# A change to a kernel

A Trainium2 kernel in raw Bass for eight cores. Each change is traced through the code before it is run; then its result is given, and at the end why.

## The inputs

From the reference program:

~~~python
D_MODEL = 1024
BATCH = 8
SEQ = 8192
DEPTH = 1
DEC_BATCH = 16
DEC_SEQ = 32
PAST_LEN = 2048
CHUNK = 64
SGU_CHUNK = 128
N_SGU_HEADS = 4
SGU_WIDTH = D_MODEL // 2
SGU_HEAD_DIM = SGU_WIDTH // N_SGU_HEADS
N_CONV_GROUPS = 4
CONV_WIDTH = D_MODEL // 2
CONV_K = 3
MIX_WIDTH = SGU_WIDTH + CONV_WIDTH
IN_PROJ = 2 * SGU_WIDTH + 3 * CONV_WIDTH
N_MEM = 256
N_MEM_HEADS = 4
MEM_HEAD_DIM = D_MODEL // N_MEM_HEADS
D_FF = -(-8 * D_MODEL // (3 * 256)) * 256
ALPHA = (2.0 * DEPTH) ** 0.25
BETA = (8.0 * DEPTH) ** -0.25
LN_EPS = 1e-5
kernel_name = 'hybrid_sgu_shortconv_memxattn_step'
def setup_inputs(seed: int = 0) -> dict:
    key = jax.random.key(seed)
    ks = iter(jax.random.split(key, 40))
    nrm = lambda shape, scale: jax.random.normal(next(ks), shape, jnp.float32) * scale
    gain = lambda shape: 1.0 + nrm(shape, 0.01)
    L = DEPTH
    return {
        'x_prompt': nrm((BATCH, SEQ, D_MODEL), 1.0),
        'x_sample': nrm((DEC_BATCH, DEC_SEQ, D_MODEL), 1.0),
        'cache_mem_k': nrm((L, DEC_BATCH, N_MEM, N_MEM_HEADS, MEM_HEAD_DIM), 1.0),
        'cache_mem_v': nrm((L, DEC_BATCH, N_MEM, N_MEM_HEADS, MEM_HEAD_DIM), BETA),
        'state_conv': nrm((L, DEC_BATCH, CONV_K - 1, CONV_WIDTH), 1.0),
        'mem_prompt': nrm((BATCH, N_MEM, D_MODEL), 1.0),
        'w_in': nrm((L, D_MODEL, IN_PROJ), D_MODEL ** -0.5),
        'sgu_ln_g': gain((L, N_SGU_HEADS, SGU_HEAD_DIM)),
        'sgu_ln_b': nrm((L, N_SGU_HEADS, SGU_HEAD_DIM), 0.01),
        'w_s': nrm((L, N_SGU_HEADS, SGU_CHUNK, SGU_CHUNK), SGU_CHUNK ** -0.5),
        'b_s': gain((L, N_SGU_HEADS, SGU_CHUNK)),
        'w_conv': nrm((L, CONV_K, CONV_WIDTH), CONV_K ** -0.5),
        'w_out': nrm((L, MIX_WIDTH, D_MODEL), BETA * MIX_WIDTH ** -0.5),
        'ln_mix_g': gain((L, D_MODEL)),
        'ln_mix_b': nrm((L, D_MODEL), 0.01),
        'w_q': nrm((L, D_MODEL, D_MODEL), D_MODEL ** -0.5),
        'w_mem_k': nrm((L, D_MODEL, D_MODEL), D_MODEL ** -0.5),
        'w_mem_v': nrm((L, D_MODEL, D_MODEL), BETA * D_MODEL ** -0.5),
        'w_mem_o': nrm((L, D_MODEL, D_MODEL), BETA * D_MODEL ** -0.5),
        'ln_mem_g': gain((L, D_MODEL)),
        'ln_mem_b': nrm((L, D_MODEL), 0.01),
        'w_gate': nrm((L, D_MODEL, D_FF), D_MODEL ** -0.5),
        'w_up': nrm((L, D_MODEL, D_FF), D_MODEL ** -0.5),
        'w_down': nrm((L, D_FF, D_MODEL), BETA * D_FF ** -0.5),
        'ln_ffn_g': gain((L, D_MODEL)),
        'ln_ffn_b': nrm((L, D_MODEL), 0.01),
    }
~~~

## The kernel

This version passes the check below. Parts that the changes do not touch are left out, as marked.

~~~python
import contextlib
import numpy as np
import concourse.bass as bass
import concourse.mybir as mybir
from concourse.bass_utils import run_bass_kernel_spmd
F32 = mybir.dt.float32
BF16 = mybir.dt.bfloat16
FP16 = mybir.dt.float16
AF = mybir.ActivationFunctionType
ALU = mybir.AluOpType
AX = mybir.AxisListType
D = 1024
DFF = 2816
ALPHA = 2.0 ** 0.25
EPS = 1e-5
ROOT = 0.5 ** 0.5
NCORES = 8
SEVEN = (1, 2, 6, 7, 5, 3, 4)
PLACE = {i: k for k, i in enumerate(SEVEN)}
# ... lines 20 to 27 stand in the diff
    def __init__(self):
        self.now = None
        self.source = {}
        self.awaits = {}
    def enter(self, engine, stg):
        self.now = (engine, stg)
    def signalled(self, event):
        if self.now is not None:
            self.source[event] = self.now
            self.awaits.setdefault(self.now, set())
    def awaited(self, event):
        if self.now is not None:
            self.awaits.setdefault(self.now, set()).add(event)
class Sig:
# ... lines 42 to 49 left out
    def up(self, *key):
        assert key not in self.count, key
        self.n += self.step
        self.count[key] = self.n
        self.journal.signalled((self.name, key))
        return self.sem, self.step
    def at(self, *key):
        self.journal.awaited((self.name, key))
        return self.sem, (1 if self.known is None else self.known[key])
# ... lines 59 to 99 left out
def weave(first, second):
    def spent(x):
        return x[1] if x[0] is None else cost(x[0])
    out = []
    ta = sum(spent(x) for x in first) or 1.0
    tb = sum(spent(x) for x in second) or 1.0
    a = b = 0.0
    i = j = 0
    while i < len(first) or j < len(second):
        if j >= len(second) or (i < len(first) and a / ta <= b / tb):
            out.append(first[i])
            a += spent(first[i])
            i += 1
        else:
            out.append(second[j])
            b += spent(second[j])
            j += 1
    return [x for x in out if x[0] is not None]
# ... lines 118 to 121 left out
LATE = {"vector": {"C": 0.9}, "scalar": {"C": 1.9, "sc": 0.8}}
# ... lines 123 to 135 left out
def stages_out(u):
    out = []
    for s in range(4):
        out += [(("o", u, 0, s), 0.0), (("st", u, "ln1", s, 0), DELAY["st"])]
    for s in range(4):
        out.append((("o", u, 1, s), 0.0))
        out += norm_steps(u, "ln1", s)
    for s in range(4):
        out += [lag(LAGS["x1t"][s]), (("x1t", u, s), 0.0)]
    return out
def stages_att(u):
    out = []
    late = []
    for n in range(2):
        for s in range(4):
            out += [(("sc", u, n, s), 0.0), (("sn", u, n, s), DELAY["sn"])]
            late.append((n, s))
            if len(late) > 2:
                out.append((("pt", u) + late[-3], 0.0))
    return out
def stages_val(u):
    out = [(("g", u, 0, 0), 0.0), (("st", u, "ln2", 0, 0), DELAY["st"]), (("pt", u, 1, 2), 0.0), (("g", u, 0, 1), 0.0),
           (("st", u, "ln2", 1, 0), DELAY["st"]), (("pt", u, 1, 3), 0.0)]
    for s in (2, 3):
        out += [(("g", u, 0, s), 0.0), (("st", u, "ln2", s, 0), DELAY["st"])]
    for s in range(4):
        out.append((("g", u, 1, s), 0.0))
        out += norm_steps(u, "ln2", s)
    return out
def stages_next(u, v):
    out = []
    for s in range(4):
        if v is not None:
            out += [(("v", v, s), 0.0), (("vn", v, s), DELAY["vn"])]
    if v is not None:
        out += stages_mix(v, (0,))
    return out + [(("x2t", u, s), 0.0) for s in range(4)]
def share(stages, part):
    total = sum(cost(x[0]) for x in stages)
    at, n = 0.0, 0
# ... lines 176 to 201 left out
def stages_dn(t):
    out = []
    for i in SEVEN:
        for g in range(3):
            out.append((("dn", t, i, g), 0.0))
# ... lines 207 to 211 left out
LANES = {
    "tensor": {"F": ("gu", "dn", "ga", "up", "pg", "pd"), "E": ("x1t", "x2t")},
    "vector": {"F": ("gu", "qm", "hs", "s2", "s4", "T", "up", "pg", "fm", "fd", "dn", "pd"), "N": ("st", "lm", "la", "lb"), "S": ("sc", "sn"),
               "V": ("v", "vn")},
    "scalar": {"E": ("x1t", "x2t"), "C": ("xin", "C"), "V": ("vn",), "X": ("x16",), "S": ("sc",), "P": ("pt",), "G": ("gu",),
               "Q": ("qs", "ga", "pg")},
    "gpsimd": {"V": ("v",), "L": ("lm",), "H": ("hs",), "Q": ("qs",), "W": ("gl", "dl")},
    "sync": {"F": ("gu", "dn", "fd", "fm", "fl"), "Y": ("ys", "xr")},
}
# ... lines 221 to 231 stand in the diff
          ("vector", "s4"): -1.9, ("vector", "sn"): -2.1, ("scalar", "C"): 4.6, ("scalar", "xin"): -1.0, ("scalar", "vn"): -5.0,
          ("scalar", "x1t"): -1.4}
WINDOW = {"tensor": 0.05, "vector": 0.1, "scalar": 0.2, "gpsimd": 0.1, "sync": 0.1}
AHEAD = 26.0
EARLY_PART = 0.05
LATE_PART = 0.6
MAIN_PART = 0.85
def spent(engine, stg):
    if engine == "tensor":
        return cost(stg)
    if engine == "vector" and stg[0] == "dn":
        return {1: 1.38, 2: 2.75, 6: 1.38, 5: 4.1, 3: 2.75, 4: 2.75}.get(stg[2], 0.0) if stg[3] == 2 else 0.05
    if engine == "vector" and stg[0] == "gu":
        return 0.69 if stg[3] in (2, 5, 4) else 0.02
# ... lines 246 to 250 left out
    for engine, stg in journal.awaits:
# ... lines 252 to 268 left out
    at = {e: {lane: 0 for lane in by} for e, by in lanes.items()}
# ... lines 270 to 307 left out
        t, _, lane, stg = best[e]
# ... lines 309 to 322 left out
def program(NT, known, orders):
# ... lines 324 to 326 left out
    S = "S"
    def din(name, shape, dt=F32):
        return nc.dram_tensor(name, shape, dt, kind="ExternalInput").ap()
    def dout(name, shape, dt=F32):
        return nc.dram_tensor(name, shape, dt, kind="ExternalOutput").ap()
# ... lines 332 to 362 left out
    with contextlib.ExitStack() as st:
# ... lines 364 to 381 left out
        snap = T("snap", [128, 4, 2, 2, 256], F32)
        lng = [T("lng%d" % i, [128, D], F32) for i in range(2)]
        lnb = [T("lnb%d" % i, [128, D], F32) for i in range(2)]
        late = T("late", [128, 2 * D], F32)
# ... lines 386 to 462 left out
        GROUPS = ((0, 1, 2), (3, 4, 5), (6, 7, 8), (9, 10))
        FORMS = [(k, c) for g in GROUPS for k in "gd" for c in g]
        def summed(k, c, i, n):
            o = (FORMS.index((k, c)) % 2) * 4096 + FSLOT[i] * 1024
            return form[:, o:o + n]
        def written(k, c, i):
            return d_form[FSLOT[i]][FORMS.index((k, c)) % 2]
        def rewritten(k, c, i):
            k2, c2 = FORMS[FORMS.index((k, c)) - 2]
            return written(k2, c2, i).at(k2, c2, FSLOT[i])
        DSLOT = (6, 2, 3)
        def dslot(c):
            return fslot(DSLOT[c % 3])
# ... lines 476 to 478 left out
        def sig(name, step=1):
            sigs[name] = Sig(st.enter_context(nc.semaphore(name)), None if known is None else known[name], step, name, journal)
            return sigs[name]
        mps, fps = sig("mps"), sig("fps")
        s_xT, s_x2T, s_PT, s_vb, s_xin, s_acc, s_exp, s_x16 = [sig("a_" + n) for n in ("xT", "x2T", "PT", "vb", "xin", "acc", "exp", "x16")]
        s_snap, s_silu, s_copy = sig("a_snap"), sig("a_silu"), sig("a_copy")
        s_vst, s_vnm, s_cx, s_conv, s_tb, s_mix = [sig("v_" + n) for n in ("vst", "vnm", "cx", "conv", "tb", "mix")]
# ... lines 486 to 492 stand in the diff
        d_mo = [sig("d_mo%d" % i, 16) for i in range(RM)]
        d_fo = [sig("d_fo%d" % i, 16) for i in range(3)]
        d_fd = [sig("d_fd%d" % i, 16) for i in range(3)]
        d_x = [sig("d_x%d" % i, 16) for i in range(10)]
        d_y = [sig("d_y%d" % i, 16) for i in range(9)]
        d_xt = [sig("d_xt%d" % i, 16) for i in range(2)]
        d_xt1 = [sig("d_xt1_%d" % i, 16) for i in range(2)]
        d_xts = sig("d_xts", 16)
        d_ck = [sig("d_ck%d" % i, 16) for i in range(2)]
        d_mem = sig("d_mem", 16)
        d_c = [sig("d_c%d" % i, 16) for i in range(6)]
        d_ln = [sig("d_ln%d" % i, 16) for i in range(3)]
        d_kvo = [sig("d_kvo%d" % i, 16) for i in range(2)]
        d_wmo, d_vs = sig("d_wmo", 16), sig("d_vs", 16)
        d_form = [[sig("d_form%d_%d" % (i, p), 16) for p in range(2)] for i in range(4)]
        d_pg = [sig("d_pg%d" % i, 16) for i in range(3)]
        d_plain = [sig("d_plain%d" % i, 16) for i in range(3)]
        d_out = sig("d_out", 16)
        BM = Banks(banks[4:8], None if known is None else known["BM"],
                   {"xt": s_xT, "v": s_vb, "xin": s_xin, "C": s_cx, "sg": s_tb, "u": s_mix, "B": s_mix, "o": s_res, "x1t": s_xT,
                    "sc": s_exp, "pt": s_PT, "g": s_res, "x2t": s_x2T, "cst": s_dc, "mt": s_copy, "kv": s_dc, "kt": s_copy,
# ... lines 514 to 577 left out
        def fdone(t, k):
            if k < 39:
                return fps.at(t, "gu", *GUSEQ[min(2 * k + 1, 76)])
            i, g = divmod(k - 39, 3)
            return fps.at(t, "dn", SEVEN[i], g)
        ORDER = [(("const",), 0.0)]
        for u, n in ((0, 4), (S, 1), (1, 4)):
            for s in range(n):
                ORDER += [(("v", u, s), 0.0), (("vn", u, s), 3.2)]
            if u == 0:
                ORDER.append((("cst",), 0.0))
        for m in range(4):
            for u, v in ((0, None), (S, 0), (1, S), (None, 1)):
                if u is not None:
# ... lines 592 to 599 stand in the diff
                    ORDER += [(("o", u, n, s), 0.0)] + (norm_steps(u, "ln1", s, False) if n else [(("st", u, "ln1", s, 0), 1.3)])
                if n and u == 0:
                    ORDER += [(("x16", S, "ln1", 0), 0.0), (("x1t", S, 0), 0.0), (("x16", 0, "ln1", 0), 0.5)]
        turns = [(0, 0), (0, 1), (0, 2), (0, 3), (1, 0), (1, 1), (1, 2), (1, 3)]
        def turning(kind, li, i):
            x = [((kind,) + turns[i], 0.0)]
            return x + ([(("x16", turns[i + 2][0], li, turns[i + 2][1]), 0.5)] if i + 2 < len(turns) else [])
        ORDER.append((("x16", 0, "ln1", 1), 0.5))
# ... lines 608 to 615 stand in the diff
            for kh in range(2):
                ORDER += [(("fa", 0, n, kh, r), 0.0) for r in range(4)]
            ORDER += [(("pt", S, n, i), 0.0) for i in range(2)]
        pair = [(u, n, s) for n in range(2) for u in (0, 1) for s in range(4)]
        for i, x in enumerate(pair):
# ... lines 621 to 656 left out
        for g in range(4):
            late = [(("fl", 0), 0.5)]
            for c in GROUPS[g]:
                if c == 0:
                    first += gated(0, 0)
                    x = [y for i in range(4, 8) for y in [lag(0.5)] + turning("x2t", "ln2", i)]
                    first += weave(gated(0, 1), x)
# ... lines 664 to 666 left out
                if g == 3:
                    late += rest + [(("fl", c - 8), 0.5)]
                    first.append((("fm", c), 1.0))
                else:
                    first += rest + [(("fm", c), 1.0)] + ([(("gl", GNEXT[c]), 1.0)] if c in GNEXT else [])
            first += downs(0, g, 4)
            rest = downs(S, g, 1) + downs(1, g, 4)
            if g == 3:
                late += rest + [(("fl", 3), 0.5)]
                first += [(("fd", c), 0.0) for c in GROUPS[g]]
            else:
                first += rest + [(("fd", c), 0.0) for c in GROUPS[g]] + [(("dl", c), 0.5) for c in GROUPS[g + 1]]
        first += last_norm(0, 4) + [(("xr", 2, s), 8.0 + s) for s in range(4)]
        n = share(first, EARLY_PART)
        ORDER += first[:n] + weave(first[n:], stages_in(2) + stages_mix(2, (0, 1)))
        n = share(late, LATE_PART)
        ORDER += weave(late[:n], stages_mix(2, (2, 3)))
        ORDER += weave(late[n:], stages_out(2) + stages_att(2) + stages_val(2))
        ORDER += stages_next(2, 3)
        for t in range(2, NT):
            u = t + 1
            more = u < NT
            line = [(("T", t), DELAY["T"])] + stages_gu(t, more) + stages_dn(t)
            if more:
                n = share(line, MAIN_PART)
                ORDER += weave(line[:n], stages_mix(u, (1, 2, 3)) + stages_out(u) + stages_att(u) + stages_val(u))
                ORDER += weave(line[n:], stages_next(u, u + 1 if u + 1 < NT else None))
            else:
                ORDER += line
        for v, n in ((LAST, 4), (S, 1)):
            if v == LAST or NT == 1:
                for s in range(n):
                    ORDER += [(("lm", v, "ln3", s), 2.5), (("la", v, "ln3", s), 3.0), (("lb", v, "ln3", s), 4.0), (("ys", v, s), 6.0)]
# ... lines 700 to 703 left out
        for stg, delay in ORDER:
# ... lines 705 to 707 left out
        def before(stg, later, gap=0.02):
# ... lines 709 to 711 left out
        for i, stg in enumerate(COPIED[2:]):
            w = ("x16", stg[1], "ln1" if stg[0] == "x1t" else "ln2", stg[2])
            when[w] = max(when[w], when[COPIED[i]] + 0.3)
        for stg, _ in reversed(ORDER):
# ... lines 716 to 724 left out
        for stg, _ in ORDER:
# ... lines 726 to 734 left out
        for i, stg in enumerate(TAKERS[:-4]):
# ... lines 736 to 738 left out
        def due(engine):
            late = LATE.get(engine, {})
            return {stg: t + i * 1e-6 + (0.0 if len(stg) > 1 and stg[1] in (0, S, 1) else late.get(stg[0], 0.0)) for i, (t, stg) in enumerate(LINE)}
        DUE = {e: due(e) for e in ("tensor", "vector", "scalar", "gpsimd", "sync")}
        for i, (stg, _) in enumerate(ORDER):
# ... lines 744 to 800 left out
        def tensor_program(e):
# ... lines 802 to 829 left out
            for stg in walk("tensor"):
# ... lines 831 to 836 left out
                if kind == "cst":
                    e.wait_ge(*d_c[4].at("gb"))
                    e.wait_ge(*d_c[3].at("bs"))
                    e.wait_ge(*s_pc.at("ones"))
# ... lines 841 to 846 left out
                    e.matmul(b[:, :], lhsT=one_sb[0:1, :], rhs=bs_sb[0:1, :], start=False, stop=True,
                             skip_group_check=True).then_inc(*mps.up(0, "cst", 3))
# ... lines 849 to 854 left out
                    e.matmul(b[:, 0:256], lhsT=one_sb[0:1, :], rhs=bss_sb[0:1, :], start=False, stop=True,
                             skip_group_check=True).then_inc(*mps.up(0, "cst", 4))
# ... lines 857 to 897 left out
                elif kind == "o":
# ... lines 899 to 902 left out
                    e.wait_ge(*s_mix.at(u, "B", 3))
# ... lines 904 to 910 left out
                elif kind == "x1t":
                    if u in (0, S):
                        e.wait_ge(*s_dc.at("identb"))
                    e.wait_ge(*s_x16.at(u, "ln1", stg[2]))
# ... lines 915 to 934 left out
                elif kind == "q":
                    dh, rh = stg[2:]
                    if dh == 0 and rh == 0:
                        e.wait_ge(*s_xT.at(S, "x1t", 0))
# ... lines 939 to 946 left out
                    if rh == 1:
                        x.then_inc(*fps.up(S, "q", dh))
                elif kind == "wq":
                    dh, rh, dp = stg[2:]
# ... lines 951 to 962 left out
                elif kind == "fa":
                    n, kh, r = stg[2:]
                    if n == 0 and kh == 0 and r == 0:
                        e.wait_ge(*s_copy.at(0, "wq", 1, 1, 1))
                        e.wait_ge(*s_dc.at(0, "kv", 0, 1, 1))
# ... lines 968 to 974 left out
                elif kind == "fg":
                    n, kh, r = stg[2:]
                    if n == 0 and kh == 0 and r == 0:
                        e.wait_ge(*s_dc.at(0, "kv", 1, 1, 1))
# ... lines 979 to 999 left out
                elif kind == "sc":
# ... lines 1001 to 1003 left out
                    e.wait_ge(*s_xT.at(u, "x1t", s))
# ... lines 1005 to 1051 left out
                elif kind in ("ga", "up"):
                    c, F = stg[2:]
                    mat = int(kind == "up")
                    if kind == "ga" and F == 0:
                        if u == 0:
                            e.wait_ge(*d_fo[GHOME[c]].at("gu", c))
# ... lines 1058 to 1076 left out
                elif kind == "pd":
                    g, n, s = stg[2:]
                    if n == 0 and s == 0:
                        if u == 0:
                            for c in GROUPS[g]:
                                e.wait_ge(*d_fd[c % 3].at("dn", c))
# ... lines 1083 to 1095 left out
                elif kind == "gu":
# ... lines 1097 to 1102 left out
                    if i == 1:
                        if c >= 2:
                            e.wait_ge(*s_snap.at(t, c - 2, 3))
                        elif t == 2:
                            e.wait_ge(*s_res.at(S, "pd", 3, 1, 0))
                            e.wait_ge(*s_res.at(1, "pd", 3, 1, 3))
                        else:
                            e.wait_ge(*s_res.at(t - 1, "dn", 3, c))
                        if c == 0:
                            e.wait_ge(*s_x2T.at(t, "x2t", 1))
                    elif i == 2:
                        if c >= 2:
                            e.wait_ge(*s_add.at(t, c - 2, 4))
                        elif t > 2:
                            e.wait_ge(*s_res.at(t - 1, "dn", 4, c))
# ... lines 1118 to 1135 left out
                    r.then_inc(*fps.up(t, "gu", c, i))
                elif kind == "dn":
# ... lines 1138 to 1146 left out
                    elif i == 7 and g == 0:
                        e.wait_ge(*s_s3.at(t, 5))
# ... lines 1149 to 1152 left out
                    for j in range(2):
                        b = banks[j] if i in (1, 6, 5, 3) else banks[2 + j]
                        if g == 0:
# ... lines 1156 to 1159 left out
                            elif i == 6:
                                e.wait_ge(*s_res.at(t, "dn", 1, j))
                            elif i == 7:
                                e.wait_ge(*s_res.at(t, "dn", 2, j))
                            elif i == 5:
                                e.wait_ge(*s_res.at(t, "dn", 6, j))
                            elif i == 3:
                                e.wait_ge(*s_res.at(t, "dn", 5, j))
                            else:
                                e.wait_ge(*s_res.at(t, "dn", 7, j))
# ... lines 1170 to 1177 left out
                        if j == 1 or g == 2:
                            r.then_inc(*(fps.up(t, "dnj", i, 0) if j == 0 else fps.up(t, "dn", i, g)))
                elif kind == "tail":
                    for w, (h, nr, v) in enumerate(((halo_s, 4, S), (halo_p, 2, u))):
                        e.wait_ge(*s_hout.at(v, 3))
# ... lines 1183 to 1187 left out
        def vector_program(e):
            def tt(out, a, b, op, s, *key):
                e.tensor_tensor(out=out, in0=a, in1=b, op=op).then_inc(*s.up(*key))
# ... lines 1191 to 1199 left out
            for stg in walk("vector"):
# ... lines 1201 to 1206 left out
                if kind == "const":
                    e.wait_ge(*s_pc.at("identf"))
                    e.tensor_copy(out=identb[:], in_=identf[:]).then_inc(*s_dc.up("identb"))
                    e.tensor_copy(out=identh[:], in_=identf[:]).then_inc(*s_dc.up("identh"))
                    e.wait_ge(*s_pc.at("bmask"))
# ... lines 1212 to 1220 left out
                elif kind == "cst":
                    e.wait_ge(*mps.at(0, "cst", 3))
                    e.tensor_copy(out=Bsb[:].rearrange("p h i -> p (h i)"), in_=BM.of(0, "cst", 3)[:]).then_inc(*s_dc.up(0, "cst", 3))
                    e.wait_ge(*mps.at(0, "cst", 4))
                    e.tensor_copy(out=Bss[:].rearrange("p h i -> p (h i)"), in_=BM.of(0, "cst", 4)[:, 0:256]).then_inc(*s_dc.up(0, "cst", 4))
# ... lines 1226 to 1239 left out
                elif kind == "vn":
# ... lines 1241 to 1243 left out
                    e.wait_ge(*s_pw.at(u, "v", s_))
                    e.scalar_tensor_tensor(out=rsv[q][0:SP, 2, :], in0=mvv[q][0:SP, :, 0], scalar=-1.0, in1=rsv[q][0:SP, 1, :],
                                           op0=ALU.mult, op1=ALU.mult).then_inc(*s_vnm.up(u, s_))
                elif kind == "C":
# ... lines 1248 to 1254 left out
                    if past(u, m, 2):
                        e.wait_ge(*s_conv.at(*past(u, m, 2), 1))
                        e.wait_ge(*s_hout.at(*past(u, m, 2)))
# ... lines 1258 to 1296 left out
                elif kind in ("o", "g"):
# ... lines 1298 to 1301 left out
                    else:
                        e.wait_ge(*s_x16.at(u, "ln1", s))
                    e.wait_ge(*ps.at(*key))
                    addres(pool.of(*key), u, s, n, SP, True, key)
                elif kind == "st":
                    li, s, n = stg[2:]
                    if li == "ln3":
                        e.wait_ge(*s_res.at(u, "pd", 3, n, s))
                    else:
                        e.wait_ge(*s_res.at(u, "o" if li == "ln1" else "g", n, s))
# ... lines 1312 to 1328 left out
                elif kind == "lb":
# ... lines 1330 to 1333 left out
                    e.wait_ge(*s_pw.at(u, li, s))
# ... lines 1335 to 1348 left out
                elif kind == "sn":
                    k2 = stg[2:]
                    q = psoft(u, *k2)
                    e.wait_ge(*s_exp.at(u, "sc", *k2))
                    e.reciprocal(out=smx[q][0:SP, 4:6], in_=smx[q][0:SP, 2:4]).then_inc(*s_rin.up(u, *k2))
                    e.wait_ge(*s_rin.at(u, *k2))
                    if u == S:
                        tt(smx[q][0:SP, 4:6], smx[q][0:SP, 4:6], bmask[:, k2[0], :], ALU.mult, s_rin, u, "mask", *k2)
                        e.wait_ge(*s_rin.at(u, "mask", *k2))
# ... lines 1358 to 1360 left out
                    x.then_inc(*s_P.up(u, *k2))
                elif kind == "up":
# ... lines 1363 to 1365 left out
                    if c and c % 3 == 0 and F == 0:
                        e.wait_ge(*fps.at(u, "pd", c // 3 - 1, 1, 3))
                    tt(hT[:, hslot(u, c, F), :], BF.of(*key)[:], sgx[F], ALU.mult, s_hq, *key)
                elif kind == "pg":
                    c = stg[2]
                    e.wait_ge(*s_silu.at(*key))
                    tt(hT_s.rearrange("p (f c) t -> p f c t", f=2)[:, :, c, :], BF.of(*key)[:, 128:256].rearrange("p (f t) -> p f t", f=2),
                       sg_s[:, 0:128].rearrange("p (f t) -> p f t", f=2), ALU.mult, s_hq, *key)
                elif kind == "fm":
                    c = stg[1]
                    g = gslot(c)
                    b11, b12, b21, b22 = [g[:, j].rearrange("p k a n -> p (k a n)") for j in range(4)]
                    e.wait_ge(*d_fo[GHOME[c]].at("gu", c))
                    if c == 0:
                        e.wait_ge(*fps.at(1, "g", 1, 3))
                    for i in (5, 6, 7, 3):
                        if c > 1:
                            e.wait_ge(*rewritten("g", c, i))
                        elif c == 1 and i == 5:
                            e.wait_ge(*d_kvo[0].at(1, 1, 0))
                            e.wait_ge(*d_kvo[1].at(1, 1, 1))
                            e.wait_ge(*fps.at(S, "sc", 1, 1))
                        if i == 5:
                            tt(summed("g", c, 5, 1024), b12, b22, ALU.add, s_sum, "g", c, 5)
                        elif i == 6:
                            e.wait_ge(*s_sum.at("g", c, 5))
                            tt(summed("g", c, 6, 1024), summed("g", c, 5, 1024), b11, ALU.subtract, s_sum, "g", c, 6)
                        elif i == 7:
                            tt(summed("g", c, 7, 1024), b11, b12, ALU.subtract, s_sum, "g", c, 7)
# ... lines 1395 to 1419 stand in the diff
                    if g:
                        e.wait_ge(*s_res.at(u, "pd", g - 1, n, s))
                    else:
                        e.wait_ge(*s_x16.at(u, "ln2", s))
                    addres(BF.of(*key), u, s, n, SP, g == 0, key)
                elif kind == "T":
                    t = u
                    b11, b12, b21, b22 = x2T[:, 0:4, 0:256], x2T[:, 0:4, 256:512], x2T[:, 4:8, 0:256], x2T[:, 4:8, 256:512]
                    e.wait_ge(*s_x2T.at(t, "x2t", 3))
                    if t == 2:
                        e.wait_ge(*fps.at(S, "pd", 3, 1, 0))
                    tt(Tb[:, 0], b12, b11, ALU.subtract, s_T, t, 1)
                    e.wait_ge(*s_T.at(t, 1))
                    tt(Tb[:, 1], b22, Tb[:, 0], ALU.subtract, s_T, t, 2)
                    tt(b12, b22, b12, ALU.subtract, s_T, t, 3)
                    e.wait_ge(*s_T.at(t, 2))
                    tt(Tb[:, 2], b21, Tb[:, 1], ALU.subtract, s_T, t, 4)
                elif kind == "gu":
                    t, c, i = stg[1:]
                    if i in (2, 5, 4):
# ... lines 1440 to 1442 left out
                        e.wait_ge(*fps.at(t, "gu", c, i))
                        e.wait_ge(*s_snap.at(t, c, j))
                        tt(x, b[:].rearrange("p (a t) -> p a t", a=2), x, ALU.add, s_add, t, c, i)
                elif kind == "qm":
# ... lines 1447 to 1450 left out
                    e.wait_ge(*s_gu.at(t, p, q))
# ... lines 1452 to 1461 left out
                elif kind == "dn":
                    t, i, g = stg[1:]
                    if g == 2:
                        for j in range(2):
                            e.wait_ge(*fps.at(t, "dnj" if j == 0 else "dn", i, 0 if j == 0 else 2))
# ... lines 1467 to 1469 left out
                            elif i == 2:
                                e.wait_ge(*s_res.at(t, "dn", 1, j))
# ... lines 1472 to 1479 left out
                            elif i == 4:
                                e.wait_ge(*s_res.at(t, "dn", 6, j))
                                addres(banks[2 + j], t, 2 + j, 0, 128, False, (t, "dn", 4, j))
                        for j in range(2):
                            if i == 5:
                                e.wait_ge(*s_res.at(t, "dn", 5, j))
                                addres(banks[2 + j], t, 2 + j, 1, 128, False, (t, "dn", 7, j))
                        for j in range(2):
                            if i in (2, 5, 3, 4):
                                e.wait_ge(*s_res.at(t, "dn", 7 if i == 5 else i, j))
                                stats("ln3", t, j if i in (2, 3) else 2 + j, 1 if i in (5, 3) else 0, 128)
                elif kind == "s2":
                    t, k = stg[1:]
                    f0 = slice(4 * k, min(4 * k + 4, 11))
                    if k == 0:
                        e.wait_ge(*fps.at(t, "dn", 1, 2))
                        e.wait_ge(*s_hs.at(t, "X", 5))
                        e.wait_ge(*s_s3.at(t, 5))
                    tt(hT[:, f0, 0:256], Xb[:, f0, :], hT[:, f0, 0:256], ALU.subtract, s_hs, t, "S2", k)
                elif kind == "s4":
# ... lines 1500 to 1502 left out
                    if k == 0:
                        e.wait_ge(*fps.at(t, "dn", 2, 2))
# ... lines 1505 to 1510 left out
        def scalar_program(e):
# ... lines 1512 to 1515 left out
            for stg in walk("scalar"):
# ... lines 1517 to 1526 left out
                elif kind == "x2t":
# ... lines 1528 to 1533 left out
                    elif u not in (0, S) and s == 0:
                        e.wait_ge(*fps.at(u - 1, "gu", 10, 4))
# ... lines 1536 to 1545 left out
                elif kind == "vn":
# ... lines 1547 to 1553 left out
                    for d in homes:
                        for h in range(4):
                            hs = slice(h * 128, (h + 1) * 128)
# ... lines 1557 to 1561 left out
                elif kind == "xin":
                    m = stg[2]
                    e.wait_ge(*ps.at(*key))
                    if past(u, m):
                        e.wait_ge(*s_cx.at(past(u, m)[0], "C", past(u, m)[1]))
                    copy(xin[:, 0:Tn], pool.of(*key)[:, 0:Tn], s_xin, *key)
                elif kind == "C":
# ... lines 1569 to 1574 left out
                    e.wait_ge(*s_hin.at(u, m))
                    if past(u, m):
                        e.wait_ge(*s_mix.at(past(u, m)[0], "B", past(u, m)[1]))
# ... lines 1578 to 1584 left out
                elif kind == "q":
                    dh, rh = stg[2:]
                    if rh == 1:
                        e.wait_ge(*fps.at(S, "q", dh))
                        copy(o16_s[:, dh * 512:(dh + 1) * 512], BF.of(S, "q", dh)[0:64, :], s_copy, S, "q", dh, scale=1.0 / 16.0)
                elif kind == "wq":
                    dh, rh, dp = stg[2:]
# ... lines 1592 to 1645 left out
                elif kind == "gu":
                    t, c, i = stg[1:]
                    if i in (1, 6, 5, 3):
                        q = {1: 0, 6: 2, 5: 3, 3: 1}[i]
                        e.wait_ge(*fps.at(t, "gu", c, i))
# ... lines 1651 to 1671 left out
        def gpsimd_program(e):
# ... lines 1673 to 1687 left out
            def gload(c):
# ... lines 1689 to 1695 left out
                else:
# ... lines 1697 to 1699 left out
                    e.wait_ge(*s_sum.at("g", b, 3))
                    e.wait_ge(*d_pg[GHOME[b]].at("g", b, 4))
                e.dma_start(out=gblock(c), in_=w_gu[c]).then_inc(*d_fo[GHOME[c]].up("gu", c))
            def dload(c):
                if c == 0:
                    e.wait_ge(*fps.at(S, "pv", 1))
                elif c < 3:
                    e.wait_ge(*mps.at(0, "fg", 1, 1, 3))
                    e.wait_ge(*fps.at(S, "g", 1, 0))
# ... lines 1709 to 1717 stand in the diff
                if u is not None and kind not in ("fm", "fd", "gl", "dl", "fl"):
                    SP, ns, Tn = size(u)
                if kind == "gl":
# ... lines 1721 to 1726 stand in the diff
                    e.dma_start(out=xT_s.rearrange("p k t -> p (k t)"), in_=xst).then_inc(*d_xts.up())
                    load(0)
                    e.wait_ge(*s_pc.at("idz"))
                    e.affine_select(out=identf[:], in_=identf[:], compare_op=ALU.not_equal, fill=1.0, base=0, pattern=[[-1, 128]],
                                    channel_multiplier=1).then_inc(*s_pc.up("identf"))
                    load(1)
                    e.memset(bmask[:], 0.0).then_inc(*s_pc.up("bmask"))
                    e.memset(one_sb, 1.0).then_inc(*s_pc.up("ones"))
                    e.memset(mhalf[:], -0.5).then_inc(*s_pc.up("mhalf"))
                    e.memset(halo_p[:], 0.0).then_inc(*s_pc.up("halo"))
# ... lines 1737 to 1741 left out
                elif kind == "v":
# ... lines 1743 to 1745 left out
                    if u == 0 and s == 0:
                        e.wait_ge(*s_pc.at("mhalf"))
# ... lines 1748 to 1750 left out
                    e.tensor_tensor(out=rsv[q][0:SP, 1, :], in0=rsv[q][0:SP, 0, :], in1=mhalf[0:SP, :], op=ALU.pow).then_inc(*s_pw.up(u, "v", s))
                elif kind == "C":
# ... lines 1753 to 1761 left out
                    elif u > 0:
                        e.wait_ge(*s_hout.at(u - 1, m))
                    else:
                        e.wait_ge(*s_pc.at("halo"))
                    e.tensor_copy(out=c3[:, :, 0:2], in_=hal).then_inc(*s_hin.up(u, m))
                elif kind == "cv":
# ... lines 1768 to 1772 left out
                    e.wait_ge(*s_cx.at(u, "C", m))
                    e.wait_ge(*s_hin.at(u, m))
                    e.tensor_copy(out=ho, in_=c3[:, :, Lg:Lg + 2]).then_inc(*s_hout.up(u, m))
# ... lines 1776 to 1781 left out
                elif kind == "lm":
# ... lines 1783 to 1785 left out
                    e.tensor_tensor(out=m[:, 3:4], in0=m[:, 2:3], in1=mhalf[0:SP, 0:1], op=ALU.pow).then_inc(*s_pw.up(u, li, s))
                elif kind == "qs":
# ... lines 1788 to 1791 left out
                    e.tensor_tensor(out=snap[:, q, 1, 0:nf, :], in0=snap[:, q, 1, 0:nf, :], in1=snap[:, q, 0, 0:nf, :],
                                    op=ALU.mult).then_inc(*s_gu.up(t, p, q))
                elif kind == "hs":
# ... lines 1795 to 1797 left out
                    e.tensor_tensor(out=hT[:, f0, 256:512], in0=hT[:, f0, 0:256], in1=hT[:, f0, 256:512], op=ALU.subtract).then_inc(*s_s3.up(t, p))
# ... lines 1799 to 1809 left out
        def sync_program(e):
# ... lines 1811 to 1830 left out
            for stg in walk("sync"):
# ... lines 1832 to 1863 left out
                elif kind == "kv":
                    w, n, dp = stg[2:]
                    e.wait_ge(*s_copy.at(0, "kv", w, n, dp))
# ... lines 1867 to 1869 left out
                elif kind == "fm":
                    c = stg[1]
                    if c == 8:
                        e.wait_ge(*fps.at(1, "up", 7, 1))
                        e.wait_ge(*fps.at(S, "pg", 7))
                        e.wait_ge(*s_sum.at("g", 7, 3))
# ... lines 1876 to 1878 left out
                    e.wait_ge(*d_fo[GHOME[c]].at("gu", c))
# ... lines 1880 to 1882 left out
                    for i in (5, 6, 7, 3):
                        e.wait_ge(*s_sum.at("g", c, i))
                        q = GPOS[(c, i)]
                        e.dma_start(out=wscG[q // 2][:, (q % 2) * 1024:(q % 2 + 1) * 1024],
                                    in_=summed("g", c, i, 1024)).then_inc(*written("g", c, i).up("g", c, FSLOT[i]))
                elif kind == "fd":
                    c = stg[1]
                    e.wait_ge(*d_fd[c % 3].at("dn", c))
                    for i, F, n in ((1, 0, 0), (2, 1, 0), (3, 1, 1)):
# ... lines 1892 to 1898 stand in the diff
                    if stg[1] == 0:
                        formed(e)
                        kept(e)
                    for n in ((3,), (4, 5), (0, 1), (6, 2))[stg[1]]:
                        if n in DSLOT:
# ... lines 1904 to 1910 stand in the diff
                            e.wait_ge(*fps.at(1, "up", c, 1))
                            e.wait_ge(*fps.at(S, "pg", c))
                            e.wait_ge(*s_sum.at("g", c, 3))
                        fload(n)
                elif kind == "gu":
# ... lines 1916 to 1922 left out
                elif kind == "dn":
# ... lines 1924 to 1997 left out
def make_in_maps(inputs, NT):
# ... lines 1999 to 2013 left out
    gu = np.stack([f(inputs[n][0]).reshape(2, 4, 128, 11, 2, 128) for n in ("w_gate", "w_up")], 6)
# ... lines 2015 to 2059 left out
~~~

## The check

Each version is built for the chip and then run in the instruction-level simulator with its race detector on. The run must end, and the outputs must be finite and agree with the reference within bounds. A version can fail by a data race, a semaphore race, a deadlock, NaN or inf, wrong values, a read of memory that it has not written, or a refusal by the build. The simulator fills memory that was never written with NaN and refuses most reads of bytes that still belong to an earlier tile.

## Change 1, to the kernel above

~~~diff
--- before.py
+++ after.py
@@ -20,8 +20,8 @@
 FSLOT = {5: 0, 6: 1, 7: 2, 3: 3, 4: 3}
 PIECES = ["v0", "v1", "x0", "b0", "x1", "b1", "x2", "b2", "x3", "b3", "o00", "o01", "o10", "o11",
           "a00", "a01", "a10", "a11", "g00", "g01", "g10", "g11"]
-OPENING = ["v0", "v1", "x0", "b0", "mk00", "mk01", "x1", "b1", "mk10", "mk11", "x2", "b2", "x3", "b3", "o00", "o01", "o10", "o11",
-           "q00", "q01", "mv00", "mv01", "q10", "q11", "mv10", "mv11"]
+OPENING = ["v0", "v1", "x0", "b0", "mk00", "mk01", "x1", "b1", "mk10", "mk11", "x2", "b2", "mv00", "mv01", "x3", "b3", "mv10", "mv11",
+           "o00", "o01", "o10", "o11", "q00", "q01", "q10", "q11"]
 RM = 5
 RF = 7
 class Journal:
@@ -221,11 +221,11 @@
 SPENT = {
     "vector": {"v": 1.95, "vn": 0.2, "C": 0.72, "cv": 1.5, "sg": 0.75, "u": 0.69, "B": 0.69, "o": 0.69, "g": 0.69, "st": 0.69, "lm": 0.45, "la": 1.34,
                "lb": 1.28, "sc": 0.69, "sn": 0.85, "gu": 0.69, "qm": 0.69, "hs": 0.42, "s2": 0.69, "s4": 0.69, "T": 2.75, "up": 0.69, "pg": 0.25,
-               "fm": 3.0, "fd": 1.7, "kv": 0.62, "pd": 0.69, "const": 2.0, "cst": 1.5},
+               "fm": 3.0, "kv": 0.62, "pd": 0.69, "const": 2.0, "cst": 1.5},
     "scalar": {"xt": 1.03, "x1t": 1.03, "x2t": 1.03, "x16": 1.05, "vn": 1.85, "xin": 0.6, "C": 0.7, "sc": 1.35, "pt": 0.6, "gu": 0.6, "qs": 0.6,
                "ga": 0.6, "pg": 0.28, "fm": 3.1, "kv": 0.6, "kt": 1.03, "fa": 0.6, "fg": 0.6, "wq": 1.03, "mt": 1.03, "q": 0.6, "qt": 0.6,
                "kts": 1.03, "pv": 0.6, "ot": 0.6},
-    "gpsimd": {"v": 1.2, "C": 0.3, "cv": 0.3, "lm": 1.6, "hs": 1.0, "B": 4.0, "qs": 1.2},
+    "gpsimd": {"fd": 5.2, "v": 1.2, "C": 0.3, "cv": 0.3, "lm": 1.6, "hs": 1.0, "B": 4.0, "qs": 1.2},
     "sync": {},
 }
 URGENT = {("vector", "la"): 3.0, ("vector", "lb"): 3.0, ("vector", "st"): 7.0, ("vector", "lm"): 1.5, ("vector", "vn"): -2.9, ("vector", "dn"): 9.5,
@@ -486,7 +486,7 @@
         s_res, s_st, s_mv, s_ve, s_lnA, s_ln = [sig("v_" + n) for n in ("res", "st", "mv", "ve", "lnA", "ln")]
         s_max, s_rin, s_P, s_T, s_add, s_hq, s_hs = [sig("v_" + n) for n in ("max", "rin", "P", "T", "add", "hq", "hs")]
         s_dc, s_sum = sig("v_const"), sig("v_sum")
-        s_pw, s_hin, s_hout, s_s3, s_gu, s_pc = [sig("p_" + n) for n in ("pw", "hin", "hout", "s3", "gu", "const")]
+        s_pw, s_hin, s_hout, s_s3, s_gu, s_pc, s_dsum = [sig("p_" + n) for n in ("pw", "hin", "hout", "s3", "gu", "const", "dsum")]
         d_m = [sig("d_m%d" % i, 16) for i in range(RM)]
         d_ms = [sig("d_ms%d" % i, 16) for i in range(RM)]
         d_f = [sig("d_f%d" % i, 16) for i in range(RF)]
@@ -592,8 +592,8 @@
                     ORDER += [(("xin", u, m), 0.0), (("C", u, m), 0.0)] + ([(("cv", 0, m), 2.8)] if u == 0 else [])
                 if v is not None:
                     ORDER += ([(("cv", v, m), 0.0)] if v != 0 else []) + [(("sg", v, m), 0.0), (("u", v, m), 0.0), (("B", v, m), 0.0)]
-                if u in (1, None) and m < 2:
-                    ORDER += [(("kv", 0, 0, m, int(u is None)), 0.0)]
+                if u in (1, None):
+                    ORDER += [(("kv", 0, m // 2, m % 2, int(u is None)), 0.0)]
         for n in range(2):
             for u, ns in ((S, 1), (0, 4), (1, 4)) if n else ((0, 4), (1, 4), (S, 1)):
                 for s in range(ns):
@@ -608,8 +608,7 @@
         for dh in range(2):
             for rh in range(2):
                 ORDER += [(("q", S, dh, rh), 0.0), (("wq", 0, dh, rh, 0), 0.0), (("wq", 0, dh, rh, 1), 0.0)]
-                for i in range(2):
-                    ORDER += turning("x1t", "ln1", dh * 4 + rh * 2 + i) + ([(("kv", 0, 1, dh, i), 0.0)] if rh else [])
+                ORDER += [x for i in range(2) for x in turning("x1t", "ln1", dh * 4 + rh * 2 + i)]
         ORDER += [(("qt", S), 0.0)]
         for n in range(2):
             ORDER += [x for i in range(2) for x in ((("sc", S, n, i), 0.0), (("sn", S, n, i), 2.5))]
@@ -1395,25 +1394,6 @@
                         else:
                             e.wait_ge(*s_sum.at("g", c, 6))
                             tt(summed("g", c, 3, 1024), b21, summed("g", c, 6, 1024), ALU.subtract, s_sum, "g", c, 3)
-                elif kind == "fd":
-                    c = stg[1]
-                    w = dslot(c)
-                    e.wait_ge(*d_fd[c % 3].at("dn", c))
-                    b11, b12, b21, b22 = w[:, 0:512], w[:, 512:1024], w[:, 1024:1536], w[:, 1536:2048]
-                    def made(i):
-                        return summed("d", c, i, 512)
-                    for i in (5, 6, 7, 4):
-                        e.wait_ge(*rewritten("d", c, i))
-                        if i == 5:
-                            tt(made(5), b12, b11, ALU.subtract, s_sum, "d", c, 5)
-                        elif i == 6:
-                            e.wait_ge(*s_sum.at("d", c, 5))
-                            tt(made(6), b22, made(5), ALU.subtract, s_sum, "d", c, 6)
-                        elif i == 7:
-                            tt(made(7), b22, b12, ALU.subtract, s_sum, "d", c, 7)
-                        else:
-                            e.wait_ge(*s_sum.at("d", c, 6))
-                            tt(made(4), b21, made(6), ALU.subtract, s_sum, "d", c, 4)
                 elif kind == "pd":
                     g, n, s = stg[2:]
                     e.wait_ge(*fps.at(*key))
@@ -1709,9 +1689,11 @@
                 else:
                     e.wait_ge(*fps.at(1, "pd", c // 3 - 1, 1, 3))
                     e.wait_ge(*fps.at(S, "pd", c // 3 - 1, 1, 0))
-                    e.wait_ge(*s_sum.at("d", c - 3, 4))
+                    e.wait_ge(*s_dsum.at("d", c - 3, 4))
                     e.wait_ge(*d_plain[c % 3].at(c - 3))
                 e.dma_start(out=dslot(c), in_=w_down[c]).then_inc(*d_fd[c % 3].up("dn", c))
+            def less(out, a, b, *key):
+                e.tensor_tensor(out=out, in0=a, in1=b, op=ALU.subtract).then_inc(*s_dsum.up(*key))
             for stg in walk("gpsimd"):
                 kind = stg[0]
                 u = stg[1] if len(stg) > 1 else None
@@ -1721,6 +1703,25 @@
                     gload(stg[1])
                 elif kind == "dl":
                     dload(stg[1])
+                elif kind == "fd":
+                    c = stg[1]
+                    w = dslot(c)
+                    e.wait_ge(*d_fd[c % 3].at("dn", c))
+                    b11, b12, b21, b22 = w[:, 0:512], w[:, 512:1024], w[:, 1024:1536], w[:, 1536:2048]
+                    def made(i):
+                        return summed("d", c, i, 512)
+                    for i in (5, 6, 7, 4):
+                        e.wait_ge(*rewritten("d", c, i))
+                        if i == 5:
+                            less(made(5), b12, b11, "d", c, 5)
+                        elif i == 6:
+                            e.wait_ge(*s_dsum.at("d", c, 5))
+                            less(made(6), b22, made(5), "d", c, 6)
+                        elif i == 7:
+                            less(made(7), b22, b12, "d", c, 7)
+                        else:
+                            e.wait_ge(*s_dsum.at("d", c, 6))
+                            less(made(4), b21, made(6), "d", c, 4)
                 elif kind == "const":
                     xrows(0)
                     e.memset(identf[:], 0.0).then_inc(*s_pc.up("idz"))
@@ -1892,7 +1893,7 @@
                         e.dma_start(out=wscD[PLACE[i] * 3 + c // 4][:, (c % 4) * 512:(c % 4 + 1) * 512],
                                     in_=dslot(c)[:, F * 1024 + n * 512:F * 1024 + (n + 1) * 512]).then_inc(*d_plain[c % 3].up(*((c,) if i == 3 else (c, i))))
                     for i in (5, 6, 7, 4):
-                        e.wait_ge(*s_sum.at("d", c, i))
+                        e.wait_ge(*s_dsum.at("d", c, i))
                         e.dma_start(out=wscD[PLACE[i] * 3 + c // 4][:, (c % 4) * 512:(c % 4 + 1) * 512],
                                     in_=summed("d", c, i, 512)).then_inc(*written("d", c, i).up("d", c, FSLOT[i]))
                 elif kind == "fl":
@@ -1904,7 +1905,7 @@
                             c = {6: 9, 2: 10, 3: 8}[n]
                             e.wait_ge(*fps.at(1, "pd", c // 3, 1, 3))
                             e.wait_ge(*fps.at(S, "pd", c // 3, 1, 0))
-                            e.wait_ge(*s_sum.at("d", c, 4))
+                            e.wait_ge(*s_dsum.at("d", c, 4))
                             e.wait_ge(*d_plain[c % 3].at(c))
                         else:
                             c = 10 if n < 2 else 9
~~~

### Trace

1. Hunks in order.
- `OPENING`: `mv00 mv01` move ahead of `x3`, and `mv10 mv11` ahead of the `o` pieces; this touches the `RM = 5` ring and its `d_mo` semaphores.
- `SPENT`: `fd` goes from vector (1.7) to gpsimd (5.2).
- Semaphores: a new `s_dsum`, named `p_dsum`.
- `ORDER`: all four `kv` pairs are placed in the mix loop; the `kv` entries between the `x1t` turns are removed.
- Vector: the `fd` block is removed.
- Gpsimd: `dload` waits on `s_dsum`; `less` and an `fd` block are added, touching `form`, `dslot`, `d_form`, `d_fd`.
- Sync: `fd` and `fl` wait on `s_dsum`.

2. Opening ring. The old order had `mk00 mk01` after `b0` and `mk10 mk11` after `b1`. The new one adds `mv00 mv01` after `b2` and `mv10 mv11` after `b3`. In `ORDER`, `("kv", 0, m // 2, m % 2, int(u is None))` gives m=0: (0,0), m=1: (0,1), m=2: (1,0), m=3: (1,1), each with dp 0 at `u == 1` and dp 1 at `u is None`. Does the ring order match consumption? After b2 comes (1,0), then x3 and b3, then (1,1), then `o`. It has the same shape as the `mk` part, with x3 needed after `mv01` just as x1 is after `mk01`. The counts agree: the old and new lists both hold 26 pieces. The ring waits and any aliasing of the kv staging are in omitted lines.

3. Consumers of the moved `kv`. `fa` waits for `s_dc.at(0, "kv", 0, 1, 1)` and `fg` for `s_dc.at(0, "kv", 1, 1, 1)`. Both still come after their producer: that of `fa` keeps its place and that of `fg` only moved earlier. Sync's `kv` waits for `s_copy.at(0, "kv", w, n, dp)` by key, so the counts follow the order. This closes as far as the printed lines show.

4. New names and operands. `Sig.up` asserts unique keys; `less` uses ("d", c, 5/6/7/4), once per c. The operands are `w = dslot(c)` and `form`, 512 columns each, in SBUF: sync moves `summed` by DMA, which cannot reach PSUM. This gpsimd tensor_tensor, a subtract on SBUF, is legal. `fd` is already in the tuple excluded from `size(u)`. No `s_sum.at("d", ...)` remains in the printed sync or gpsimd code.

5. Do the Pool-to-Pool reads hold? `made(6)` reads `made(5)` after `s_dsum.at("d", c, 5)`. `made(4)` reads `made(6)` after `s_dsum.at("d", c, 6)`. `made(7)` reads only the weights. Closed.

6. Can gpsimd wait on itself for ever? `dload(3)` waits for `s_dsum.at("d", 0, 4)`, produced by `fd 0` on the same queue. `ORDER` puts `("fd", 0..2)` before `("dl", 3..5)`. The queue order is built from `journal.awaits`, in lines left out, but `signalled` and `awaited` record exactly this event. `fd 0` waits for `d_form` completions from sync, which need vector's `g1`, and `g1` does not need `fd 0`. No cycle appears.

7. Reuse of `form`. `FORMS` is g0 g1 g2 d0 d1 d2 g3 g4 g5 d3 d4 d5 g6 g7 g8 d6 d7 d8 g9 g10 d9 d10. Half = index % 2, so the earlier user of a half is two entries back: d0 follows g1, d1 follows g2, d2 follows d0, g3 follows d1, g4 follows d2, g5 follows g3. Later, d3 follows g4, g6 follows d4, g9 follows d7, g10 follows d8 and d9 follows g9.

8. What does `rewritten` protect? For i=5 it waits for `written(k2, c2, 5)`, the DMA that copied slot 0 out. Sync issued that DMA after waiting for sum 5 only. So it proves that sum 5 was written and copied out. It does not cover the other reader of slot 0, the engine instruction that computes sum 6. The same holds for slot 1, read by sum 4 or 3.

9. In the passing code every such reader and the next writer were both on vector, whose own waits on `s_sum` between the two put the engine reader first. After the change g forms stay on vector and d forms are on gpsimd, which are separate instruction streams synchronised only by semaphores (the Trainium skill's architecture overview).

10. Trip g3 over d1. Index 4 and index 6 both give half 0, and FSLOT[5]=0 gives offset 0. Gpsimd runs `less(made(6), b22, made(5), "d", 1, 6)`, reading `form[:, 0:512]`. Vector then runs `tt(summed("g", 3, 5, 1024), b12, b22, ...)`, writing `form[:, 0:1024]`. Its waits are `d_fo[GHOME[3]].at("gu", 3)` and `rewritten("g", 3, 5)`, the DMA of d1's sum 5. That DMA needs only `s_dsum.at("d", 1, 5)`. Neither wait implies ("d", 1, 6). The overlap is 512 columns, a write after a read on two engines.

11. Does another edge supply it? Vector never waits on `s_dsum`; the only waiters printed are gpsimd and sync. Sync's later DMAs in `fd 1` wait for ("d", 1, 6) and ("d", 1, 4), and `rewritten("g", 3, 6)` would carry that to vector, but only after the i=5 write has been issued. `gload` could carry gpsimd progress through `d_fo`, but a load of block 3 comes from a `gl` placed after an earlier `fm`, ahead of `fd 1` in `ORDER`; GNEXT itself is left out.

12. Incidental edges: `vn` and the mix stages of tile 2 are woven into `first`, and vector waits there on `s_pw` and `s_hout`. One falling between `fd 1` and `fm 3` would order that pair by chance. The same gap exists for g4 over d2, g6 over d4, g7 over d5, g9 over d7 and g10 over d8, and it would have to be covered each time. The schedule lines are left out, so full coverage cannot be shown.

13. The opposite direction, d0 over g1. Gpsimd writes slot 0 after the DMA of g1's sum 5, while vector reads that slot for sum 6. Here `gload` waits for `s_sum.at("g", b, 3)` of the block it replaces, and those `gl` stages stand before `fd 0`, so this pair is probably ordered. For d9 over g9, block 9 is in the last group and no later block takes its place, so that support is missing. That pair too rests on an incidental wait.

14. Are the weight slots safe? `dload(c)` overwrites after `s_dsum.at("d", c - 3, 4)`, the last of four gpsimd sums, together with the pd waits and `d_plain`. `fl` uses the same event. Closed.

15. Weighing. The opening reorder, the operands, the Pool chain and the slot reloads hold. The handover of `form` between gpsimd and vector waits only for the DMA reader and loses vector's own waits on `s_sum` that covered the engine reader. The first place is vector's g3 sum 5 against gpsimd's d1 sum 6, with several repeats. A data race is the forecast; a pass would need incidental waits to order every such pair.

Verdict before the run: it fails with a data race (chance of passing: 34 in 100).

### Result

The version failed with a data race.

~~~text
RaceCondition: Single-core race (core 0)
WRITE(snap) without proper synchronization with prior op READ(snap) which is Pool instruction #140, but this WRITE is only synchronized with Pool instructions through #139.
Prior Instruction I-41181 :  PL TensorTensor out=[dt.float16@snap_set+1024:[[8192, 128], [1, 512]]] in=[dt.float16@fring_set+5632:[[14336, 128], [1, 512]], dt.float16@snap_set:[[8192, 128], [1, 512]]] op=AluOpType.subtract  update:S[p_dsum]++1
Current Instruction I-26322 : DVE TensorTensor out=[dt.float16@snap_set:[[8192, 128], [1, 1024]]] in=[dt.float16@fring_set+9216:[[14336, 128], [1, 1024]], dt.float16@fring_set+11264:[[14336, 128], [1, 1024]]] op=AluOpType.add  update:S[v_sum]++1
~~~

## Trying a fix

Step 10 found it: the READ, Pool #140, is a "d" sum 6 using snap_set+0; the DVE WRITE is a "g" sum 5 covering it, synchronized only through #139. Inputs at fring_set+5632 mean c % 3 == 1. Both directions need the previous owner's final sum, covering every printed cross-engine handover.

~~~diff
--- before.py
+++ after.py
@@ -471,4 +471,7 @@
             k2, c2 = FORMS[FORMS.index((k, c)) - 2]
             return written(k2, c2, i).at(k2, c2, FSLOT[i])
+        def finished(k, c):
+            k2, c2 = FORMS[FORMS.index((k, c)) - 2]
+            return s_sum.at("g", c2, 3) if k2 == "g" else s_dsum.at("d", c2, 4)
         DSLOT = (6, 2, 3)
         def dslot(c):
@@ -1380,4 +1383,6 @@
                     for i in (5, 6, 7, 3):
                         if c > 1:
+                            if i == 5:
+                                e.wait_ge(*finished("g", c))
                             e.wait_ge(*rewritten("g", c, i))
                         elif c == 1 and i == 5:
@@ -1712,4 +1717,6 @@
                         return summed("d", c, i, 512)
                     for i in (5, 6, 7, 4):
+                        if i == 5:
+                            e.wait_ge(*finished("d", c))
                         e.wait_ge(*rewritten("d", c, i))
                         if i == 5:
~~~

The last sum, 3 or 4, follows the engine reads of slots 0 and 1, so one wait before sum 5 closes both slots, and the DMA waits stay. Each awaited stage stands earlier in `ORDER`, so no cycle is expected. The added events can shift the generated queue orders, and the earlier `kv` stages or left-out users of `snap` may hide another fault. A pass is more likely than not. Chance of passing: 74 in 100.

The patched version passed the check.

The run confirms that the printed waits pass the check; the patched version was not run on a chip. The patch cures the fault and keeps `fd` on gpsimd. It also adds order: slot 0 needs only sum 6, yet the wait is for the last sum, and six same-queue handovers such as g5 over g3 gain a wait. That gives up some possible overlap. The residue c % 3 rests on `fslot`, a left-out line. The gpsimd wait was not tested alone.

## Why change 1 failed

The deciding rule, from the architecture overview of the Trainium skill, is that engines run in parallel and are ordered only by semaphores. Before the change both kinds of sum ran on vector, whose own waits on `s_sum` placed each engine reader ahead of the next writer. A chip could be harmed if Pool reads the slot only after vector has passed its own wait and written: Pool may then read g data (not run).

The trace in hindsight. The forecast was right, and by the reported cause. Steps 8 to 10 decided it, and they hold. By `FORMS` there are six d-to-g handovers: g3/d1, g4/d2, g6/d4, g7/d5, g9/d7 and g10/d8. Which pair the run stopped at is not named. The offsets in the message put it in half 0, which leaves g3/d1, g6/d4 and g9/d7.

The run settles the doubt of step 12: incidental waits did not order at least one pair.

Step 13's second suspected fault, d9 over g9, was not reported by the run, which stopped at the first race, so it stays unproven. Step 13 leaves out d10 over g10, which by `FORMS` has the same gap. The patched version orders both through the wait for `s_sum.at("g", c2, 3)`. Steps 2, 3, 11 and 12 leaned on left-out lines (ring waits, GNEXT, the woven schedule), and step 13's "probably ordered" for d0 over g1 was a guess.

To carry over. When some of the sums that share a scratch buffer move to another engine, list every reader of each slot, including the sums computed from earlier sums. Check that the next writer is ordered after every one of them, by a wait, an explicit drain or a chain of waits, and not only after the DMA that copied the slot out.
